# A change to a kernel

A Trainium2 kernel in raw Bass. Each change is traced through the code before it is run; then its result is given, and at the end why.

## The inputs

From the reference program:

~~~python
D_MODEL = 2048
BATCH = 1
SEQ = 256
DEPTH = 1
HEAD_DIM = 64
MIX_WIDTH = D_MODEL
A_WIDTH = MIX_WIDTH // 2
B_WIDTH = MIX_WIDTH - A_WIDTH
A_HEADS = A_WIDTH // HEAD_DIM
B_Q_HEADS = B_WIDTH // HEAD_DIM
B_KV_HEADS = max(1, B_Q_HEADS // 8)
B_GROUP = B_Q_HEADS // B_KV_HEADS
KV_B_WIDTH = B_KV_HEADS * HEAD_DIM
QKV_WIDTH = 3 * A_WIDTH + B_WIDTH + 2 * KV_B_WIDTH
DILATED_PATTERNS = ((128, 1), (512, 4), (2048, 16))
SWA_WINDOW = 128
BLOCK = 128
D_FF = ((8 * D_MODEL // 3 + 255) // 256) * 256
PLE_DIM = 256
ALIBI_MAX_BIAS = 8.0
EPS = 1e-6
kernel_name = 'hybrid_dilated_swa_macaron_layer'
_drawn_inputs = setup_inputs
def setup_inputs(seed: int = 0) -> dict:
    key = jax.random.key(seed)
    keys = jax.random.split(key, 32)
    ctr = [0]
    def nk():
        ctr[0] += 1
        return keys[ctr[0] - 1]
    def w(shape, fan_in):
        return jax.random.normal(nk(), (DEPTH,) + shape, jnp.float32) * (fan_in ** -0.5)
    def gain(n):
        return 1.0 + 0.05 * jax.random.normal(nk(), (DEPTH, n), jnp.float32)
    def small(shape, scale):
        return scale * jax.random.normal(nk(), (DEPTH,) + shape, jnp.float32)
    return {
        'x': jax.random.normal(nk(), (BATCH, SEQ, D_MODEL), jnp.float32),
        'p': jax.random.normal(nk(), (DEPTH, BATCH, SEQ, PLE_DIM), jnp.float32),
        'g_ffn1_pre': gain(D_MODEL),
        'w_ffn1_gate': w((D_MODEL, D_FF), D_MODEL),
        'w_ffn1_up': w((D_MODEL, D_FF), D_MODEL),
        'w_ffn1_down': w((D_FF, D_MODEL), D_FF),
        'g_ffn1_post': gain(D_MODEL),
        'g_mix_pre': gain(D_MODEL),
        'w_qkv': w((D_MODEL, QKV_WIDTH), D_MODEL),
        'b_qkv': small((QKV_WIDTH,), 0.02),
        'attn_sinks': small((B_KV_HEADS, B_GROUP), 1.0),
        'g_out_a': gain(A_WIDTH),
        'g_out_b': gain(B_WIDTH),
        'w_o': w((MIX_WIDTH, D_MODEL), MIX_WIDTH),
        'b_o': small((D_MODEL,), 0.02),
        'g_mix_post': gain(D_MODEL),
        'g_ffn2_pre': gain(D_MODEL),
        'w_ffn2_gate': w((D_MODEL, D_FF), D_MODEL),
        'w_ffn2_up': w((D_MODEL, D_FF), D_MODEL),
        'w_ffn2_down': w((D_FF, D_MODEL), D_FF),
        'g_ffn2_post': gain(D_MODEL),
        'g_ple_pre': gain(D_MODEL),
        'w_ple_gate': w((D_MODEL, D_MODEL), D_MODEL),
        'w_ple_proj': w((PLE_DIM, D_MODEL), PLE_DIM),
        'g_ple_post': gain(D_MODEL),
    }
def setup_inputs(seed=0):
    import zlib
    import numpy as np
    out = dict(_drawn_inputs(seed))
    spreads = {}
    factors = {'g_out_b': 2.67,
     'b_o': 4.583,
     'g_ffn2_pre': 2.939,
     'g_ffn2_post': 4.181,
     'g_ple_pre': 17.917,
     'g_out_a': 3.781,
     'g_ple_post': 3.139}
    for name, (base, spread) in spreads.items():
        noise = np.random.default_rng([zlib.crc32(name.encode()), seed]).standard_normal(out[name].shape)
        drawn = base * np.exp(spread * noise) if base else spread * noise
        out[name] = jnp.asarray(drawn.astype(out[name].dtype))
    for name, factor in factors.items():
        out[name] = (out[name] * factor).astype(out[name].dtype)
    return out
~~~

## The kernel

This version passes the check below. Parts that the changes do not touch are left out, as marked.

~~~python
from contextlib import ExitStack
import concourse.bass as bass
from concourse import mybir
F32 = mybir.dt.float32
F32R = mybir.dt.float32r
BF16 = mybir.dt.bfloat16
I32 = mybir.dt.int32
ALU = mybir.AluOpType
ACT = mybir.ActivationFunctionType
AX = mybir.AxisListType
P = 128
NB = 512
RING = 4
CPS = 2
EPS = 1e-6
HD = 64
WARM_1, WARM_2 = 6, 6
BIG = 1e30
VW = HD + 2
def layer_program(nc, x, p, g_ffn1_pre, w_ffn1_gate, w_ffn1_up, w_ffn1_down, g_ffn1_post,
                  g_mix_pre, w_qkv, b_qkv, attn_sinks, g_out_a, g_out_b, w_o, b_o, g_mix_post,
                  g_ffn2_pre, w_ffn2_gate, w_ffn2_up, w_ffn2_down, g_ffn2_post,
                  g_ple_pre, w_ple_gate, w_ple_proj, g_ple_post, out):
    _, S, D = x.shape
    F = w_ffn1_gate.shape[2]
    QKV = w_qkv.shape[2]
    PLE = p.shape[3]
    AW = g_out_a.shape[1]
    AH = AW // HD
    BH = attn_sinks.shape[1] * attn_sinks.shape[2]
    KVH = attn_sinks.shape[1]
    H = AH + BH
    T = S // P
    KC = D // P
    FC = F // P
    NBD = D // NB
    FB = F // NB
    CB = NB // P
    KS, FS = KC // CPS, FC // CPS
    QB, TAIL = QKV // NB, QKV % NB
    PC = PLE // P
# ... lines 42 to 46 left out
    S_QKV = S_DOWN1 + NBD * FS
    S_WO = S_QKV + (QB + 1) * KS
    S_FFN2 = S_WO + NBD * KS
    S_DOWN2 = S_FFN2 + 2 * KS * FB
    S_PROJ = S_DOWN2 + NBD * FS
    S_GATE = S_PROJ + NBD
    S_END = S_GATE + NBD * KS
    QH = 3 * AW
    KB = QH + BH * HD
    VB = KB + KVH * HD
    ZK, ZQ, ZKB = AW, 2 * AW, 2 * AW + BH * HD
    ZW = ZKB + KVH * HD
    QKV_BLOCKS = [(QH, NB), (KB, TAIL), (QH + NB, NB)] + [(part * AW + half * NB, NB)
                                                          for half in range(AW // NB) for part in range(3)]
    assert len(QKV_BLOCKS) == QB + 1 and sum(w for _, w in QKV_BLOCKS) == QKV
    B_QKV = 2 * FB + NBD
    B_WO = B_QKV + QB + 1
    B_FFN2 = B_WO + NBD
    B_PROJ = B_FFN2 + 2 * FB + NBD
    B_GATE = B_PROJ + NBD
    BPB = CB // CPS
    XU = KC // CPS
    U_X1 = 0
    U_H1 = U_X1 + XU
    U_MIX = U_H1 + BPB * FB
    U_O = U_MIX + XU
    U_X2 = U_O + XU
    U_H2 = U_X2 + XU
    U_P = U_H2 + BPB * FB
    U_PLE = U_P + 1
    UW = NB // BPB
    O_UNITS = list(range(XU // 2, XU)) + list(range(XU // 2))
    X_UNITS = list(range(XU))
    J_IN1, J_POST1, J_MIX, J_OB, J_OA, J_POSTM, J_IN2, J_POST2, J_PLE, J_POSTP = range(10)
    NJOB = 10
    OBLK = AW // NB
    squares = [T * (OBLK if j in (J_OA, J_OB) else NBD) for j in range(NJOB)]
    Q = [sum(squares[:j]) for j in range(NJOB + 1)]
    R_MIX, R_O, R_X2, R_PLE, R_OUT = (XU * k for k in range(5))
    CREDIT = 2
    PAIRS_B, PAIRS = BH // 2, H // 2
    NSLOT = (QB + 1) * KS
    L_KEYS = 2 * KS
    L_HEAD = L_KEYS + 2
    L_COUNT = L_KEYS + 4 * 5 + 3
    G_TAIL = (NSLOT - L_HEAD) // 2
    G_VALS = BH + AH // 2
    assert L_HEAD + 2 * (G_TAIL - 1) + 1 == NSLOT - 1 and G_TAIL - G_VALS < 4
    def slot_width(n):
        return TAIL if isinstance(n, int) and S_QKV + KS <= n < S_QKV + 2 * KS else NB
    def rows(w):
        return w[0].rearrange("(c p) n -> p c n", p=P)
    with ExitStack() as ctx:
        where = [(nc.sbuf_base + 127) // 128 * 128]
        def sb(name, shape, dt=F32):
            size = 4 if dt != BF16 else 2
            for d in shape[1:]:
                size *= d
            t = nc.alloc_sbuf_tensor_at(name, shape, dt, offset=where[0])
            where[0] += (size + 31) // 32 * 32
            return t
        def sem(name):
            return ctx.enter_context(nc.semaphore(name))
        raw = sb("raw", [P, RING, CPS, NB])
        w_high = sb("w_high", [P, RING, CPS, NB], F32R)
        w_rest = sb("w_rest", [P, RING, CPS, NB], F32R)
        x_high = sb("x_high", [P, KC, S], F32R)
        x_rest = sb("x_rest", [P, KC, S], F32R)
        resid = sb("resid", [P, T, D])
        branch = sb("branch", [P, T, D])
        silu_g = branch[:, 0, 0:T * NB].rearrange("p (t n) -> p t n", t=T)
        hidden = branch[:, 1, 0:T * NB].rearrange("p (t n) -> p t n", t=T)
        gain_row = sb("gain_row", [P, 2, NB])
        ident = sb("ident", [P, P])
        NG = 5
        G_FFN1, G_MIX, G_O, G_FFN2, G_PLE = (KC * k for k in range(NG))
        gain_T = sb("gain_T", [P, NG * KC])
        junk = sb("junk", [P, 2, NB], BF16)
        stat = sb("stat", [P, NJOB, T, NBD])
        ssum = sb("ssum", [P, NJOB, T])
        msq = sb("msq", [P, NJOB, T])
        rstd = sb("rstd", [P, NJOB, T])
        minus_half = sb("minus_half", [P, T])
        sinks = sb("sinks", [P, BH])
        spare = sb("spare", [P, 4])
        turns_from = where[0]
        h_high = sb("h_high", [P, FC, S], F32R)
        h_rest = sb("h_rest", [P, FC, S], F32R)
        turns_to = where[0]
        assert turns_to <= nc.sbuf_usable_end
        where[0] = turns_from
        z = sb("z", [P, T, ZW])
        bias_row = sb("bias_row", [P, QKV])
        vals = sb("vals", [P, T, AH + KVH, VW])
        k_swap = sb("k_swap", [P, T, KVH * HD])
        kb_T = sb("kb_T", [P, 2, S])
        qk_T = sb("qk_T", [P, 2, 2, S])
        dist_i = sb("dist_i", [P, 3 * P], I32)
# ... lines 145 to 150 left out
        score = sb("score", [P, 2, 3 * P])
        prob = sb("prob", [P, 2, 3 * P])
        PTR = 4
        prob_T = sb("prob_T", [P, PTR, 3 * P])
        peak = sb("peak", [P, 2, T])
        neg_peak = sb("neg_peak", [P, 2, T])
        neg_sinks = sb("neg_sinks", [P, BH])
        sink_e = sb("sink_e", [P, BH, T])
        denom = sb("denom", [P, 2 * T])
        assert where[0] <= turns_to
        where[0] = turns_from
        p_sb = sb("p_sb", [P, T, PLE])
        assert where[0] <= turns_from + CPS * S * 4
        p_high = sb("p_high", [P, PC, S], F32R)
        p_rest = sb("p_rest", [P, PC, S], F32R)
        emb = sb("emb", [P, T, D])
        ple_row = sb("ple_row", [P, D])
        sig = sb("sig", [P, T, NB])
        gated = sb("gated", [P, T, NB])
        assert where[0] <= turns_to
        where[0] = turns_from
        gain_in = sb("gain_in", [(NG - 1) * KC, P])
        gain1_in = sb("gain1_in", [KC, P])
        bank = [ctx.enter_context(nc.psum_tensor(f"bank{i}", [P, NB], F32)) for i in range(8)]
        acc = [bank[0:2], bank[2:4]]
        turn = bank[4:8]
        w_landed = [sem(f"w_landed{k}") for k in range(RING)]
        w_high_done, w_rest_done, w_used = sem("w_high_done"), sem("w_rest_done"), sem("w_used")
        x_landed = [sem(f"x_landed{k}") for k in range(XU)]
        gain1_landed, gains_landed = sem("gain1_landed"), sem("gains_landed")
        sinks_landed, p_landed = sem("sinks_landed"), sem("p_landed")
        row_landed = [sem("row_landed0"), sem("row_landed1")]
        bias_landed, mix_rows_landed = sem("bias_landed"), sem("mix_rows_landed")
        ple_row_landed, out_landed = sem("ple_row_landed"), sem("out_landed")
        pool_step, dve_step = sem("pool_step"), sem("dve_step")
        ident_ready, dist_ready = sem("ident_ready"), sem("dist_ready")
        gain_turned, gain_T_ready = sem("gain_turned"), sem("gain_T_ready")
        resid_ready = sem("resid_ready")
        turned = sem("turned")
        turn_high = sem("turn_high")
        turn_rest = sem("turn_rest")
        silu_ready, hidden_ready = sem("silu_ready"), sem("hidden_ready")
        squared, summed, rstd_ready = sem("squared"), sem("summed"), sem("rstd_ready")
# ... lines 194 to 202 left out
        def wait_prob_T(eng, h):
            if h < BH:
                eng.wait_ge(prob_T_b, h + 1)
            else:
                eng.wait_ge(prob_T_a, h - BH + 1)
        pair_bank, o_bank = bank[6], bank[7]
        def score_bank(g):
            return bank[0] if g > G_TAIL and (g - G_TAIL) % 2 else bank[4]
        def prob_bank(g):
            return bank[1] if g > G_TAIL and (g - G_TAIL) % 2 else bank[5]
        def blocks_for_pair(pr):
            if pr < PAIRS_B:
                return 2 if pr < PAIRS_B // 2 else 3
            return 5 if pr < (PAIRS_B + PAIRS) // 2 else 8
        def blocks_for_values(h):
            if h < BH:
                return 2
            return 6 if h < G_VALS else 9
        block = ctx.enter_context(nc.Block())
        @block.sync
        def _(sp):
            def load(n, k, src):
                if not (isinstance(n, int) and n < RING):
                    sp.wait_ge(w_rest_done, n - (RING - 1))
                sp.dma_start(raw[:, k, :, 0:src.shape[2]], src).then_inc(w_landed[k], 16)
            def load_block(n, w, slots, col, k0=0, s0=0, width=NB):
                v = rows(w)
                for s in range(s0, slots):
                    load(n + s, (k0 + s) % RING, v[:, CPS * s:CPS * s + CPS, bass.ds(col, width)])
            def ffn(n0, wg, wu, s0=0):
                load_block(n0, wg, KS, 0, s0=s0)
                load_block(n0 + KS, wu, KS, 0)
                with sp.Fori(1, FB) as i:
                    load_block(n0 + 2 * KS * i, wg, KS, NB * i)
                    load_block(n0 + KS + 2 * KS * i, wu, KS, NB * i)
            def down(n0, w, gain, blocks):
                with sp.Fori(0, NBD // 2) as j:
                    for h in range(2):
                        sp.wait_ge(branch_ready, CREDIT - 1 + blocks + 2 * j + h)
                        sp.dma_start(gain_row[:, h, :], gain[:, bass.ds(2 * NB * j + NB * h, NB)].to_broadcast([P, NB])
                                     ).then_inc(row_landed[h], 16)
                        load_block(n0 + FS * h + 2 * FS * j, w, FS, 2 * NB * j + NB * h, k0=FS * h)
            xv = x[0].rearrange("(t p) d -> p t d", p=P)
            for k in range(XU):
                sp.dma_start(resid[:, :, k * UW:(k + 1) * UW],
                             xv[:, :, k * UW:(k + 1) * UW]).then_inc(x_landed[k], 16)
                if k < RING or k % 2:
                    s = k if k < RING else RING + (k - RING) // 2
                    load(s, s % RING, rows(w_ffn1_gate)[:, CPS * s:CPS * s + CPS, 0:NB])
            ffn(S_FFN1, w_ffn1_gate, w_ffn1_up, RING + (XU - RING) // 2)
            down(S_DOWN1, w_ffn1_down, g_ffn1_post, 0)
            for i, (col, width) in enumerate(QKV_BLOCKS):
# ... lines 255 to 278 left out
            for nb in range(NBD):
                sp.wait_ge(resid_ready, R_OUT + BPB * (nb + 1))
                sp.dma_start(ov[:, :, nb * NB:(nb + 1) * NB],
                             resid[:, :, nb * NB:(nb + 1) * NB]).then_inc(out_landed, 16)
            sp.wait_ge(out_landed, 16 * NBD)
        @block.gpsimd
        def _(pool):
            steps = [0]
            def step(ins):
                steps[0] += 1
                ins.then_inc(pool_step, 1)
                pool.wait_ge(pool_step, steps[0])
            step(nc.gpsimd.memset(ident[:], 0.0))
            nc.gpsimd.affine_select(out=ident[:], in_=ident[:], compare_op=ALU.not_equal, fill=1.0,
                                    base=0, pattern=[[-1, P]], channel_multiplier=1).then_inc(ident_ready, 1)
            step(nc.gpsimd.memset(minus_half[:], -0.5))
            def factor(job):
                by = 4.0 if job in (J_POST1, J_POST2) else 1.0
                width = AW if job in (J_OA, J_OB) else D
                pool.wait_ge(summed, job + 1)
                step(nc.gpsimd.tensor_scalar(msq[:, job, :], ssum[:, job, :], by / width, by * EPS,
                                             ALU.mult, ALU.add))
                nc.gpsimd.tensor_tensor(rstd[:, job, :], msq[:, job, :], minus_half[:], ALU.pow
                                        ).then_inc(rstd_ready, 1)
            factor(J_IN1)
            factor(J_POST1)
            factor(J_MIX)
# ... lines 306 to 313 left out
            for job in (J_OB, J_OA, J_POSTM, J_IN2, J_POST2, J_PLE, J_POSTP):
                factor(job)
        @block.tensor
        def _(pe):
            def use_slot(n, k, high, rest, chunk, pair, first, last, width=NB):
                pe.wait_ge(w_rest_done, n + 1)
                for c in range(CPS):
                    for t in range(T):
                        o = pair[t][:, 0:width]
                        xh = high[:, chunk + c, t * P:(t + 1) * P]
                        xr = rest[:, chunk + c, t * P:(t + 1) * P]
                        nc.tensor.matmul(o, xh, w_high[:, k, c, 0:width], start=first and c == 0, stop=False)
                        nc.tensor.matmul(o, xh, w_rest[:, k, c, 0:width], start=False, stop=False)
                        ins = nc.tensor.matmul(o, xr, w_high[:, k, c, 0:width], start=False,
                                               stop=last and c == CPS - 1)
                ins.then_inc(w_used, 1)
            def turn_chunks(src, b):
                for c in range(CPS):
                    for t in range(T):
                        ins = nc.tensor.transpose(b[:, (c * T + t) * P:(c * T + t + 1) * P], src(t, c), ident[:])
                ins.then_inc(turned, 1)
            def turn_unit(src, u0, k, unit, sem_, need):
                pe.wait_ge(sem_, need)
                free = u0 + max(0, k - len(turn) + 1)
                if free:
                    pe.wait_ge(turn_rest, free)
                turn_chunks(lambda t, c: src(t, CPS * unit + c), turn[k % len(turn)])
            def lead_block(n0, b, u0, turn_k, units=X_UNITS, turned_before=0, width=NB):
                for k in range(turned_before, 2):
                    turn_k(k)
                for s in range(KS):
                    pe.wait_ge(turn_rest, u0 + s + 1)
                    use_slot(n0 + s, s % RING, x_high, x_rest, CPS * units[s], acc[b % 2], s == 0, s == KS - 1, width)
                    if s + 2 < KS and s + 2 >= turned_before:
                        turn_k(s + 2)
            def x_block(n0, b, units=X_UNITS, width=NB):
                for s in range(KS):
                    use_slot(n0 + s, s % RING, x_high, x_rest, CPS * units[s], acc[b % 2], s == 0, s == KS - 1, width)
            def resid_chunk(t, c):
                return resid[:, t, c * P:(c + 1) * P]
            def o_chunk(t, c):
                at = c * P if c < AW // P else ZQ + c * P - AW
                return z[:, t, at:at + P]
            def warm_up(times):
                for _ in range(times):
                    nc.tensor.matmul(bank[3][:, 0:P], ident[:], ident[:], start=True, stop=True)
            def turn_x(k):
                turn_unit(resid_chunk, U_X1, k, k, x_landed[k], 16)
                if k == 0:
                    pe.wait_ge(gain1_landed, 16)
                    nc.tensor.transpose(bank[2][:, 0:KC], gain1_in[:], ident[0:KC, 0:KC]).then_inc(gain_turned, 1)
                if k < 2:
                    warm_up(WARM_2)
            def turn_gains():
                pe.wait_ge(gains_landed, 16 * NG)
                pe.wait_ge(gain_T_ready, 1)
                n = (NG - 1) * KC
                nc.tensor.transpose(bank[2][:, 0:n], gain_in[0:n, :], ident[0:n, 0:n]).then_inc(gain_turned, 1)
            def ffn(n0, b0, u_x, u_h, f):
                even, odd = acc[b0 % 2], acc[(b0 + 1) % 2]
                def turn_hidden(i):
                    pe.wait_ge(hidden_ready, f * FB + i)
                    pe.wait_ge(turn_rest, u_h - BPB + BPB * i)
                    for j in range(BPB):
                        turn_chunks(lambda t, c: hidden[:, t, (CPS * j + c) * P:(CPS * j + c + 1) * P], turn[j])
                if f:
                    pe.wait_ge(biased, T * (NBD - 1))
                    lead_block(n0, b0, u_x, lambda k: turn_unit(resid_chunk, u_x, k, k, resid_ready, R_X2 + k + 1))
                    pe.wait_ge(biased, T * NBD)
                else:
                    lead_block(n0, b0, u_x, turn_x)
                    turn_gains()
                    pe.wait_ge(gain_T_ready, 2)
                x_block(n0 + KS, b0 + 1)
                with pe.Fori(1, FB) as i:
                    n = n0 + 2 * KS * i
                    pe.wait_ge(silu_ready, f * FB + i)
                    for s in range(KS):
                        use_slot(n + s, s % RING, x_high, x_rest, CPS * s, even, s == 0, s == KS - 1)
                        if s == 1:
                            turn_hidden(i)
                    pe.wait_ge(hidden_ready, f * FB + i)
                    for s in range(KS):
                        use_slot(n + KS + s, s % RING, x_high, x_rest, CPS * s, odd, s == 0, s == KS - 1)
                turn_hidden(FB)
            def down(n0, b0, u_h, f):
                pe.wait_ge(silu_ready, f * FB + FB)
                with pe.Fori(0, NBD // 2) as j:
                    for h in range(2):
                        pe.wait_ge(branch_ready, CREDIT - 1 + 2 * NBD * f + 2 * j + h)
                        for s in range(FS):
                            pe.wait_ge(turn_rest, u_h + s + 1)
                            use_slot(n0 + FS * h + s + 2 * FS * j, (FS * h + s) % RING, h_high, h_rest, CPS * s,
                                     acc[(b0 + h) % 2], s == 0, s == FS - 1)
            pe.wait_ge(ident_ready, 1)
            warm_up(WARM_1)
            ffn(S_FFN1, 0, U_X1, U_H1, 0)
            down(S_DOWN1, 2 * FB, U_H1, 0)
            def turn_shared_keys():
                pe.wait_ge(z_ready, 2)
                pe.wait_ge(swap_ready, 2 * T)
                pe.wait_ge(turn_rest, U_MIX + XU)
                for t in range(T):
                    nc.tensor.transpose(pair_bank[:, t * P:(t + 1) * P], z[:, t, ZKB:ZKB + P], ident[:])
                for t in range(T):
                    ins = nc.tensor.transpose(pair_bank[:, S + t * P:S + (t + 1) * P], k_swap[:, t, :], ident[:])
                ins.then_inc(pair_turned, 1)
            def turn_pair(pr):
# ... lines 422 to 426 left out
                for t in range(T):
                    ins = nc.tensor.transpose(pair_bank[:, t * P:(t + 1) * P], z[:, t, at:at + P], ident[:])
                if pr >= PAIRS_B:
                    for t in range(T):
                        ins = nc.tensor.transpose(pair_bank[:, S + t * P:S + (t + 1) * P],
                                                  z[:, t, ZK + at:ZK + at + P], ident[:])
                ins.then_inc(pair_turned, 1)
            def turn_count():
                pe.wait_ge(count_ready, 1)
                pe.wait_ge(pair_T_ready, 7)
                for c in range(3):
                    ins = nc.tensor.transpose(pair_bank[:, c * P:(c + 1) * P], count[:, c * P:(c + 1) * P], ident[:])
                ins.then_inc(count_turned, 1)
            def scores(g):
# ... lines 441 to 452 left out
                b = score_bank(g)
                nc.tensor.matmul(b[:, 0:S], q[:, P:S], k, start=True, stop=True)
                nc.tensor.matmul(b[:, S:S + P], q[:, 0:P], k[:, 0:P], start=True, stop=True).then_inc(scored, 1)
            def turn_prob(h):
                pe.wait_ge(prob_ready, h + 1)
                if h > G_TAIL:
                    if h > G_TAIL + 1:
                        wait_prob_T(pe, h - 2)
                elif h:
                    wait_prob_T(pe, h - 1)
                for c in range(3):
                    ins = nc.tensor.transpose(prob_bank(h)[:, c * P:(c + 1) * P],
                                              prob[:, h % 2, c * P:(c + 1) * P], ident[:])
                ins.then_inc(prob_turned, 1)
            def weigh(h):
                wait_prob_T(pe, h)
                pe.wait_ge(z_ready, blocks_for_values(h))
                pe.wait_ge(ones_ready, 1)
                if h % 2 == 0 and h:
                    pe.wait_ge(o_ready, h // 2)
                v = AH + h // (BH // KVH) if h < BH else h - BH
                w = prob_T[:, h % PTR, :]
                o = [o_bank[:, (h % 2 * T + t) * VW:(h % 2 * T + t + 1) * VW] for t in range(T)]
                nc.tensor.matmul(o[1], w[:, 0:P], vals[:, 0, v, :], start=True, stop=False)
                nc.tensor.matmul(o[1], w[:, P:2 * P], vals[:, 1, v, :], start=False, stop=True)
                nc.tensor.matmul(o[0], w[:, 2 * P:3 * P], vals[:, 0, v, :], start=True, stop=True
                                 ).then_inc(weighed, 1)
            def turn_mix(k):
                turn_unit(resid_chunk, U_MIX, k, k, resid_ready, R_MIX + k + 1)
            turn_mix(0)
            turn_mix(1)
            for L in range(NSLOT):
                i, s = divmod(L, KS)
                if i == 0:
                    pe.wait_ge(turn_rest, U_MIX + s + 1)
                if i >= 2 and s == 0:
                    pe.wait_ge(z_ready, i - 1)
                use_slot(S_QKV + L, s % RING, x_high, x_rest, CPS * s, acc[(B_QKV + i) % 2], s == 0, s == KS - 1,
                         QKV_BLOCKS[i][1])
                if L + 2 < XU:
                    turn_mix(L + 2)
                g = (L - L_HEAD) // 2
                if L == L_KEYS:
                    turn_shared_keys()
                elif L >= L_HEAD and L % 2 == 0:
                    if 0 < g <= G_VALS:
                        weigh(g - 1)
                    scores(g)
                elif L > L_KEYS:
                    if g >= 0:
                        turn_prob(g)
# ... lines 504 to 515 left out
            def turn_o(k):
                turn_unit(o_chunk, U_O, k, O_UNITS[k], resid_ready, R_O + k + 1)
            pe.wait_ge(o_ready, PAIRS)
            lead_block(S_WO, B_WO, U_O, turn_o, O_UNITS)
            for nb in range(1, NBD):
                if nb >= 2:
                    pe.wait_ge(biased, T * (nb - 1))
                x_block(S_WO + KS * nb, B_WO + nb, O_UNITS)
            ffn(S_FFN2, B_FFN2, U_X2, U_H2, 1)
            down(S_DOWN2, B_FFN2 + 2 * FB, U_H2, 1)
            def turn_ple(k):
                turn_unit(resid_chunk, U_PLE, k, k, resid_ready, R_PLE + k + 1)
            pe.wait_ge(p_landed, 16)
            pe.wait_ge(turn_rest, U_P)
            turn_chunks(lambda t, c: p_sb[:, t, c * P:(c + 1) * P], turn[len(turn) - 1])
            pe.wait_ge(turn_rest, U_PLE)
            for nb in range(NBD):
                if nb < 2:
# ... lines 534 to 541 left out
            for nb in range(1, NBD):
                if nb == 1:
                    pe.wait_ge(emb_ready, NBD)
                else:
                    pe.wait_ge(sig_ready, T * (nb - 1))
                x_block(S_GATE + KS * nb, B_GATE + nb)
        @block.scalar
        def _(act):
            def high(n, k):
                if isinstance(n, int) and n >= S_END:
                    return
                act.wait_ge(w_landed[k], 4 * n - 4 * k + 16)
                if not (isinstance(n, int) and n < RING):
                    act.wait_ge(w_used, n - (RING - 1))
                width = slot_width(n)
                nc.scalar.copy(w_high[:, k, :, 0:width], raw[:, k, :, 0:width]).then_inc(w_high_done, 1)
            def ahead(n, s0, count_, k0=0):
                for s in range(s0, s0 + count_):
                    high(n + s + RING, (k0 + s) % RING)
            def square(q, src, job, t, b):
                if not (isinstance(q, int) and q < 2):
                    act.wait_ge(squared, q - 1)
                nc.scalar.activation(junk[:, t % 2, :], src, ACT.Square, accum_out=stat[:, job, t, b]
                                     ).then_inc(squared, 1)
            def col(b):
                return slice(b, b + 1)
            def blk(b):
                return slice(b * NB, (b + 1) * NB)
            def x_unit(u0, k, unit, gain):
                act.wait_ge(turned, u0 + k + 1)
                for c in range(CPS):
                    ch = CPS * unit + c
                    ins = nc.scalar.activation(x_high[:, ch, :], turn[k % len(turn)][:, c * S:(c + 1) * S],
                                               ACT.Copy, scale=gain_T[:, gain + ch:gain + ch + 1])
                ins.then_inc(turn_high, 1)
            def square_resid(job, nb):
                for t in range(T):
                    square(Q[job] + T * nb + t, resid[:, t, blk(nb)], job, t, col(nb))
            def boundary(u0, gain, n0, job):
                act.wait_ge(gain_T_ready, 2)
                for k in range(XU):
                    x_unit(u0, k, k, gain)
                    if k >= RING:
                        high(n0 + k, k % RING)
                    if k % BPB == 1:
                        square_resid(job, k // BPB)
            def ffn(n0, b0, u_h, job):
                def silu(i):
                    act.wait_ge(w_used, n0 + KS + 2 * KS * i)
                    for t in range(T):
                        ins = nc.scalar.activation(silu_g[:, t, :], acc[b0 % 2][t][:], ACT.Silu,
                                                   scale=rstd[:, job, t:t + 1])
                    ins.then_inc(silu_ready, 1)
                def hidden_high(i):
                    for j in range(BPB):
                        act.wait_ge(turned, u_h - BPB + j + 1 + BPB * i)
                        nc.scalar.copy(h_high[:, bass.ds(CB * i - CB + CPS * j, CPS), :],
                                       turn[j][:].rearrange("p (c s) -> p c s", c=CPS)).then_inc(turn_high, 1)
                ahead(n0, KS - RING, RING - 1)
                act.wait_ge(rstd_ready, job + 1)
                silu(0)
                ahead(n0, KS - 1, KS + 1)
                with act.Fori(1, FB) as i:
                    n = n0 + 2 * KS * i
                    ahead(n, 0, 3)
                    hidden_high(i)
                    ahead(n, 3, KS - 4)
                    silu(i)
                    ahead(n, KS - 1, KS + 1)
                hidden_high(FB)
            def down(n0, b0, job):
                for nb in range(NBD):
                    n = n0 + FS * nb
                    ahead(n, 0, FS - 1, FS * nb)
                    act.wait_ge(w_used, n + FS)
                    for t in range(T):
                        square(Q[job] + T * nb + t, acc[(b0 + nb) % 2][t][:], job, t, col(nb))
                    ahead(n, FS - 1, 1, FS * nb)
            act.dma_start(gain1_in[:], g_ffn1_pre[0].rearrange("(c p) -> c p", p=P)).then_inc(gain1_landed, 16)
            act.wait_ge(ident_ready, 1)
            nc.scalar.activation(spare[:, 2:3], ident[:, 0:1], ACT.Silu)
            act.wait_ge(x_landed[0], 16)
            for n, g in enumerate((g_mix_pre, None, g_ffn2_pre, g_ple_pre)):
                for src, at in [(g_out_a, 0), (g_out_b, AW // P)] if g is None else [(g, 0)]:
                    v = src[0].rearrange("(c p) -> c p", p=P)
                    act.dma_start(gain_in[n * KC + at:n * KC + at + v.shape[0], :], v).then_inc(gains_landed, 16)
            act.dma_start(sinks[:], attn_sinks.rearrange("a k g -> a (k g)").to_broadcast([P, BH])
                          ).then_inc(sinks_landed, 16)
            act.wait_ge(gain_T_ready, 1)
            for k in range(XU):
                x_unit(U_X1, k, k, G_FFN1)
                high(k, k % RING)
                if k % BPB == 1:
                    square_resid(J_IN1, k // BPB)
            ffn(S_FFN1, 0, U_H1, J_IN1)
            down(S_DOWN1, 2 * FB, J_POST1)
            boundary(U_MIX, G_MIX, S_QKV, J_MIX)
            def pair_out(pr):
                act.wait_ge(pair_turned, pr + 2)
                if pr >= 2:
                    act.wait_ge(scored, 2 * pr - 2)
                n = 1 if pr < PAIRS_B else 2
                nc.scalar.copy(qk_T[:, pr % 2, 0:n, :], pair_bank[:, 0:n * S].rearrange("p (n s) -> p n s", n=n)
                               ).then_inc(pair_T_ready, 1)
            def exps(g):
                act.wait_ge(peak_ready, g + 1)
                if g >= 2:
                    act.wait_ge(prob_turned, g - 1)
                nc.scalar.activation(prob[:, g % 2, 0:S], score[:, g % 2, 0:S], ACT.Exp,
                                     bias=neg_peak[:, g % 2, 1:2], scale=HD ** -0.5)
                if g < BH:
                    nc.scalar.activation(sink_e[:, g, :], neg_peak[:, g % 2, :], ACT.Exp, bias=sinks[:, g:g + 1])
                nc.scalar.activation(prob[:, g % 2, S:S + P], score[:, g % 2, S:S + P], ACT.Exp,
                                     bias=neg_peak[:, g % 2, 0:1], scale=HD ** -0.5).then_inc(prob_ready, 1)
            def prob_T_out(h):
                act.wait_ge(prob_turned, h + 1)
                if h >= PTR:
                    act.wait_ge(weighed, h - PTR + 1)
                nc.scalar.copy(prob_T[:, h % PTR, :], prob_bank(h)[:, 0:3 * P]).then_inc(prob_T_b, 1)
            def square_o(job, b, t):
                at = (ZQ if job == J_OB else 0) + b * NB
                square(Q[job] + T * b + t, z[:, t, at:at + NB], job, t, col(b))
            act.wait_ge(sinks_landed, 16)
            for L in range(NSLOT):
                if L >= KS - RING:
                    high(S_QKV + L + RING, L % RING)
                g = (L - L_HEAD) // 2
                if L == L_KEYS:
# ... lines 670 to 691 left out
            for t in range(T):
                square_o(J_OA, 1, t)
            for k in range(XU):
                x_unit(U_O, k, O_UNITS[k], G_O)
                if k >= RING:
                    high(S_WO + k, k % RING)
            for nb in range(NBD):
                n = S_WO + KS * nb
                ahead(n, 0 if nb else KS - RING, KS - 1 if nb else RING - 1)
                for t in range(T):
                    act.wait_ge(biased, T * nb + t + 1)
                    square(Q[J_POSTM] + T * nb + t, branch[:, t, blk(nb)], J_POSTM, t, col(nb))
                ahead(n, KS - 1, 1)
            boundary(U_X2, G_FFN2, S_FFN2, J_IN2)
            ffn(S_FFN2, B_FFN2, U_H2, J_IN2)
            down(S_DOWN2, B_FFN2 + 2 * FB, J_POST2)
            act.wait_ge(turned, U_P + 1)
            nc.scalar.copy(p_high[:].rearrange("p c s -> p (c s)"), turn[len(turn) - 1][:]).then_inc(turn_high, 1)
            act.dma_start(ple_row[:], g_ple_post[:, :].to_broadcast([P, D])).then_inc(ple_row_landed, 16)
            for nb in range(NBD):
# ... lines 712 to 714 left out
                ins.then_inc(emb_ready, 1)
                high(S_GATE + nb, nb)
                if nb >= 2:
                    x_unit(U_PLE, nb - 2, nb - 2, G_PLE)
            for k in range(2, XU):
                x_unit(U_PLE, k, k, G_PLE)
                if k >= RING:
                    high(S_GATE + k, k % RING)
            for nb in range(NBD):
                square_resid(J_PLE, nb)
            for nb in range(NBD):
                n = S_GATE + KS * nb
# ... lines 727 to 740 left out
        def _(dve):
            steps = [0]
            def step(ins):
                steps[0] += 1
                ins.then_inc(dve_step, 1)
                dve.wait_ge(dve_step, steps[0])
            def rest(n, k):
                if isinstance(n, int) and n >= S_END:
                    return
                dve.wait_ge(w_high_done, n + 1)
                width = slot_width(n)
                nc.vector.tensor_tensor(w_rest[:, k, :, 0:width], raw[:, k, :, 0:width],
                                        w_high[:, k, :, 0:width].bitcast(F32), ALU.subtract).then_inc(w_rest_done, 1)
            def ahead(n, s0, count_, k0=0):
                for s in range(s0, s0 + count_):
                    rest(n + s + RING, (k0 + s) % RING)
            def blk(b):
                return slice(b * NB, (b + 1) * NB)
            def reduce(job):
                dve.wait_ge(squared, Q[job + 1])
                nc.vector.reduce_sum(ssum[:, job, :], stat[:, job, :, 0:squares[job] // T], axis=AX.X
                                     ).then_inc(summed, 1)
            def x_rest_unit(u0, k, unit, gain):
                dve.wait_ge(turn_high, u0 + k + 1)
                for c in range(CPS):
                    ch = CPS * unit + c
                    ins = nc.vector.scalar_tensor_tensor(
                        out=x_rest[:, ch, :], in0=turn[k % len(turn)][:, c * S:(c + 1) * S],
                        scalar=gain_T[:, gain + ch:gain + ch + 1], in1=x_high[:, ch, :].bitcast(F32),
                        op0=ALU.mult, op1=ALU.subtract)
                ins.then_inc(turn_rest, 1)
            def add_branch(job):
                def update(k):
                    at = slice(k * UW, (k + 1) * UW)
                    for t in range(T):
                        ins = nc.vector.scalar_tensor_tensor(out=resid[:, t, at], in0=branch[:, t, at],
                                                             scalar=rstd[:, job, t:t + 1], in1=resid[:, t, at],
                                                             op0=ALU.mult, op1=ALU.add)
                    ins.then_inc(resid_ready, 1)
                return update
            def boundary(u0, gain, n0, update):
                dve.wait_ge(gain_T_ready, 2)
                update(0)
                for k in range(XU):
                    if k + 1 < XU:
                        update(k + 1)
                    x_rest_unit(u0, k, k, gain)
                    if k >= RING:
                        rest(n0 + k, k % RING)
            def ffn(n0, b0, u_h, job, f):
                def gate_up(i):
                    dve.wait_ge(w_used, n0 + 2 * KS + 2 * KS * i)
                    dve.wait_ge(silu_ready, f * FB + 1 + i)
                    for t in range(T):
                        ins = nc.vector.scalar_tensor_tensor(out=hidden[:, t, :], in0=acc[(b0 + 1) % 2][t][:],
                                                             scalar=rstd[:, job, t:t + 1], in1=silu_g[:, t, :],
                                                             op0=ALU.mult, op1=ALU.mult)
                    ins.then_inc(hidden_ready, 1)
                def hidden_rest(i):
                    for j in range(BPB):
                        chunks = bass.ds(CB * i - CB + CPS * j, CPS)
                        dve.wait_ge(turn_high, u_h - BPB + j + 1 + BPB * i)
                        nc.vector.tensor_tensor(h_rest[:, chunks, :], turn[j][:].rearrange("p (c s) -> p c s", c=CPS),
                                                h_high[:, chunks, :].bitcast(F32), ALU.subtract).then_inc(turn_rest, 1)
                ahead(n0, KS - RING, KS + RING - 1)
                dve.wait_ge(rstd_ready, job + 1)
                gate_up(0)
                ahead(n0, 2 * KS - 1, 1)
                with dve.Fori(1, FB) as i:
                    n = n0 + 2 * KS * i
                    ahead(n, 0, 3)
                    hidden_rest(i)
                    ahead(n, 3, 2 * KS - 4)
                    gate_up(i)
                    ahead(n, 2 * KS - 1, 1)
                hidden_rest(FB)
            def down(n0, b0, job, f):
                for nb in range(NBD):
                    n = n0 + FS * nb
                    ahead(n, 0, FS - 1, FS * nb)
                    dve.wait_ge(row_landed[nb % 2], 16 * (2 * f + nb // 2 + 1))
                    for t in range(T):
                        if nb == NBD - 1 and t == T - 1:
                            reduce(job)
                        dve.wait_ge(squared, Q[job] + T * nb + t + 1)
                        ins = nc.vector.tensor_tensor(branch[:, t, blk(nb)], acc[(b0 + nb) % 2][t][:],
                                                      gain_row[:, nb % 2, :], ALU.mult)
                    ins.then_inc(branch_ready, 1)
                    ahead(n, FS - 1, 1, FS * nb)
                dve.wait_ge(branch_ready, CREDIT + (2 * f + 1) * NBD)
                dve.wait_ge(rstd_ready, job + 1)
            nc.vector.memset(spare[:, 0:1], 0.0).then_inc(branch_ready, CREDIT)
            dve.wait_ge(gain_turned, 1)
            nc.vector.tensor_copy(gain_T[:, 0:KC], bank[2][:, 0:KC]).then_inc(gain_T_ready, 1)
            dve.wait_ge(gain_T_ready, 1)
            for k in range(XU):
                x_rest_unit(U_X1, k, k, G_FFN1)
                rest(k, k % RING)
            dve.wait_ge(gain_turned, 2)
            nc.vector.tensor_copy(gain_T[:, KC:NG * KC], bank[2][:, 0:(NG - 1) * KC]).then_inc(gain_T_ready, 1)
            reduce(J_IN1)
            ffn(S_FFN1, 0, U_H1, J_IN1, 0)
            down(S_DOWN1, 2 * FB, J_POST1, 0)
            boundary(U_MIX, G_MIX, S_QKV, add_branch(J_POST1))
            reduce(J_MIX)
            def project_out(i):
                col, width = QKV_BLOCKS[i]
                dve.wait_ge(w_used, S_QKV + KS * (i + 1))
                if col < 2 * AW:
                    parts = [(0, width, col, None)]
                elif col < QH:
                    parts = [(0, width, None, (col - 2 * AW) // HD)]
                elif col < KB:
                    parts = [(0, width, ZQ + col - QH, None)]
                else:
                    parts = [(0, VB - KB, ZKB, None), (VB - KB, width, None, AH)]
                for at, to, dst, head in parts:
                    for t in range(T):
                        src, b = acc[(B_QKV + i) % 2][t][:, at:to], bias_row[:, col + at:col + to]
                        if head is None:
                            o = z[:, t, dst:dst + to - at]
                        else:
                            o = vals[:, t, head:head + (to - at) // HD, 0:HD]
                            src = src.rearrange("p (h d) -> p h d", d=HD)
                            b = b.rearrange("p (h d) -> p h d", d=HD)
                        ins = nc.vector.scalar_tensor_tensor(out=o, in0=src, scalar=rstd[:, J_MIX, t:t + 1], in1=b,
                                                             op0=ALU.mult, op1=ALU.add)
                ins.then_inc(z_ready, 1)
            def table_b():
                dve.wait_ge(dist_ready, 2)
                step(nc.vector.tensor_copy(dist[:], dist_i[:]))
                step(nc.vector.tensor_scalar(dist_b[:], dist[:], 0.0, BIG, ALU.is_lt, ALU.mult))
                step(nc.vector.tensor_scalar(count[:], dist[:], float(P), BIG, ALU.is_ge, ALU.mult))
                step(nc.vector.tensor_tensor(dist_b[:], dist_b[:], count[:], ALU.add))
                step(nc.vector.tensor_tensor(dist_b[:], dist_b[:], dist[:], ALU.add))
                dve.wait_ge(sinks_landed, 16)
                step(nc.vector.tensor_scalar(neg_sinks[:], sinks[:], -1.0, None, ALU.mult))
            def table_near():
                step(nc.vector.tensor_scalar(count[:], dist[:], float(P), None, ALU.is_le))
            def table_dilated(dil):
                step(nc.vector.tensor_scalar(bits[:], dist_i[:], dil - 1, None, ALU.bitwise_and))
                step(nc.vector.tensor_copy(dist_a[:], bits[:]))
                step(nc.vector.scalar_tensor_tensor(out=count[:], in0=dist_a[:], scalar=0.0, in1=count[:],
                                                    op0=ALU.is_equal, op1=ALU.add))
            def table_count():
                nc.vector.scalar_tensor_tensor(out=count[:], in0=dist[:], scalar=0.0, in1=count[:],
                                               op0=ALU.is_ge, op1=ALU.mult).then_inc(count_ready, 1)
                dve.wait_ge(count_ready, 1)
            def table_a():
                step(nc.vector.tensor_scalar(dist_a[:], count[:], 0.0, BIG, ALU.is_equal, ALU.mult))
                step(nc.vector.tensor_tensor(dist_a[:], dist_a[:], dist[:], ALU.add))
# ... lines 892 to 909 left out
            def prob_T_out(h):
                dve.wait_ge(prob_turned, h + 1)
                dve.wait_ge(weighed, h - PTR + 1)
                nc.vector.tensor_tensor(prob_T[:, h % PTR, :], prob_bank(h)[:, 0:3 * P], count_T[:], ALU.mult
                                        ).then_inc(prob_T_a, 1)
# ... lines 915 to 930 left out
            def scale_o(k):
                unit = O_UNITS[k]
                job = J_OA if unit < XU // 2 else J_OB
                at = unit * UW if unit < XU // 2 else ZQ - AW + unit * UW
                for t in range(T):
                    ins = nc.vector.tensor_scalar(z[:, t, at:at + UW], z[:, t, at:at + UW], rstd[:, job, t:t + 1],
                                                  None, ALU.mult)
                ins.then_inc(resid_ready, 1)
            for L in range(NSLOT):
# ... lines 940 to 967 left out
                if L == L_HEAD + 2 * BH + 6 + 2 * T * OBLK:
                    dve.wait_ge(rstd_ready, J_OB + 1)
                    dve.wait_ge(o_ready, PAIRS_B)
                    for k in range(XU // 2):
                        scale_o(k)
                if s == KS - 1:
# ... lines 974 to 998 left out
            def gain_mix(nb, last):
                for t in range(T):
                    if last and t == T - 1:
                        reduce(J_POSTM)
                    dve.wait_ge(squared, Q[J_POSTM] + T * nb + t + 1)
                    ins = nc.vector.tensor_tensor(branch[:, t, blk(nb)], branch[:, t, blk(nb)],
                                                  bias_row[:, D + nb * NB:D + (nb + 1) * NB], ALU.mult)
                ins.then_inc(branch_ready, 1)
# ... lines 1007 to 1027 left out
            nc.vector.tensor_tensor(p_rest[:].rearrange("p c s -> p (c s)"), turn[len(turn) - 1][:],
                                    p_high[:].rearrange("p c s -> p (c s)").bitcast(F32), ALU.subtract
                                    ).then_inc(turn_rest, 1)
            for k in range(XU):
                if k + 1 < XU:
# ... lines 1033 to 1060 left out
_OUT = (1, 256, 2048)
def kernel(**inputs):
# ... lines 1063 to 1067 left out
    for name, value in inputs.items():
        a = _np.ascontiguousarray(value)
        arrays[f"in_{name}"] = a
        args[name] = nc.dram_tensor(f"in_{name}", a.shape, mybir.dt.from_np(a.dtype), kind="ExternalInput").ap()
    out = nc.dram_tensor("out_h", _OUT, F32, kind="ExternalOutput").ap()
# ... lines 1073 to 1076 left out
~~~

## The check

Each version is built for the chip and then run in the instruction-level simulator with its race detector on. The run must end, and the outputs must be finite and agree with the reference within bounds. A version can fail by a data race, a semaphore race, a deadlock, NaN or inf, wrong values, a read of memory that it has not written, or a refusal by the build. The simulator fills memory that was never written with NaN and refuses most reads of bytes that still belong to an earlier tile. The race detector takes semaphore waits and drains, with what follows from them, as order. Queue order serves between TensorE's matmuls and transposes, except in the row-tile case below; on another engine it does not order a compute instruction's write after an earlier compute instruction's read, whatever the distance. It also counts as data races, when nothing orders them, two engines on one PSUM bank and 32-partition quadrant, reads included; two matmuls from different row tiles of one tiling mode into one bank and quadrant; and two Pool instructions in which different Q7 cores both read or both write the same 16 partitions, the cores being counted from each operand's start partition. A wait on an engine's compute instruction covers its earlier compute instructions. Most reads of SBUF or PSUM bytes last written under another tensor's name are refused, padding included.

## Change 1, to the kernel above

~~~diff
--- before.py
+++ after.py
@@ -120,6 +120,7 @@
         ident = sb("ident", [P, P])
         NG = 5
         G_FFN1, G_MIX, G_O, G_FFN2, G_PLE = (KC * k for k in range(NG))
+        gain_in = branch[0:(NG - 1) * KC, 0, T * NB:T * NB + P]
         gain_T = sb("gain_T", [P, NG * KC])
         junk = sb("junk", [P, 2, NB], BF16)
         stat = sb("stat", [P, NJOB, T, NBD])
@@ -169,7 +170,6 @@
         gated = sb("gated", [P, T, NB])
         assert where[0] <= turns_to
         where[0] = turns_from
-        gain_in = sb("gain_in", [(NG - 1) * KC, P])
         gain1_in = sb("gain1_in", [KC, P])
         bank = [ctx.enter_context(nc.psum_tensor(f"bank{i}", [P, NB], F32)) for i in range(8)]
         acc = [bank[0:2], bank[2:4]]
@@ -366,9 +366,9 @@
                     warm_up(WARM_2)
             def turn_gains():
                 pe.wait_ge(gains_landed, 16 * NG)
-                pe.wait_ge(gain_T_ready, 1)
+                pe.wait_ge(turn_rest, U_X1 + XU)
                 n = (NG - 1) * KC
-                nc.tensor.transpose(bank[2][:, 0:n], gain_in[0:n, :], ident[0:n, 0:n]).then_inc(gain_turned, 1)
+                nc.tensor.transpose(turn[3][:, 0:n], gain_in, ident[0:n, 0:n]).then_inc(gain_turned, 1)
             def ffn(n0, b0, u_x, u_h, f):
                 even, odd = acc[b0 % 2], acc[(b0 + 1) % 2]
                 def turn_hidden(i):
@@ -382,9 +382,10 @@
                     pe.wait_ge(biased, T * NBD)
                 else:
                     lead_block(n0, b0, u_x, turn_x)
+                    pe.wait_ge(gain_T_ready, 1)
+                x_block(n0 + KS, b0 + 1)
+                if not f:
                     turn_gains()
-                    pe.wait_ge(gain_T_ready, 2)
-                x_block(n0 + KS, b0 + 1)
                 with pe.Fori(1, FB) as i:
                     n = n0 + 2 * KS * i
                     pe.wait_ge(silu_ready, f * FB + i)
@@ -620,19 +621,18 @@
             act.dma_start(gain1_in[:], g_ffn1_pre[0].rearrange("(c p) -> c p", p=P)).then_inc(gain1_landed, 16)
             act.wait_ge(ident_ready, 1)
             nc.scalar.activation(spare[:, 2:3], ident[:, 0:1], ACT.Silu)
-            act.wait_ge(x_landed[0], 16)
+            act.wait_ge(gain_T_ready, 1)
+            for k in range(XU):
+                x_unit(U_X1, k, k, G_FFN1)
+                high(k, k % RING)
+                if k % BPB == 1:
+                    square_resid(J_IN1, k // BPB)
             for n, g in enumerate((g_mix_pre, None, g_ffn2_pre, g_ple_pre)):
                 for src, at in [(g_out_a, 0), (g_out_b, AW // P)] if g is None else [(g, 0)]:
                     v = src[0].rearrange("(c p) -> c p", p=P)
                     act.dma_start(gain_in[n * KC + at:n * KC + at + v.shape[0], :], v).then_inc(gains_landed, 16)
             act.dma_start(sinks[:], attn_sinks.rearrange("a k g -> a (k g)").to_broadcast([P, BH])
                           ).then_inc(sinks_landed, 16)
-            act.wait_ge(gain_T_ready, 1)
-            for k in range(XU):
-                x_unit(U_X1, k, k, G_FFN1)
-                high(k, k % RING)
-                if k % BPB == 1:
-                    square_resid(J_IN1, k // BPB)
             ffn(S_FFN1, 0, U_H1, J_IN1)
             down(S_DOWN1, 2 * FB, J_POST1)
             boundary(U_MIX, G_MIX, S_QKV, J_MIX)
@@ -805,6 +805,9 @@
                 ahead(n0, KS - RING, KS + RING - 1)
                 dve.wait_ge(rstd_ready, job + 1)
                 gate_up(0)
+                if not f:
+                    dve.wait_ge(gain_turned, 2)
+                    nc.vector.tensor_copy(gain_T[:, KC:NG * KC], turn[3][:, 0:(NG - 1) * KC]).then_inc(gain_T_ready, 1)
                 ahead(n0, 2 * KS - 1, 1)
                 with dve.Fori(1, FB) as i:
                     n = n0 + 2 * KS * i
@@ -836,8 +839,6 @@
             for k in range(XU):
                 x_rest_unit(U_X1, k, k, G_FFN1)
                 rest(k, k % RING)
-            dve.wait_ge(gain_turned, 2)
-            nc.vector.tensor_copy(gain_T[:, KC:NG * KC], bank[2][:, 0:(NG - 1) * KC]).then_inc(gain_T_ready, 1)
             reduce(J_IN1)
             ffn(S_FFN1, 0, U_H1, J_IN1, 0)
             down(S_DOWN1, 2 * FB, J_POST1, 0)
~~~

### Trace

1. The diff, hunk by hunk.
 - `gain_in` becomes a view `branch[0:(NG - 1) * KC, 0, T * NB:T * NB + P]`.
 - Its own SBUF tensor goes, so `gain1_in` moves down to `turns_from`.
 - `turn_gains` waits on `turn_rest` instead of `gain_T_ready`, and transposes into `turn[3]` instead of `bank[2]`.
 - PE `ffn`, f=0: waits `gain_T_ready` 1, runs the up `x_block`, then calls `turn_gains`; the wait for `gain_T_ready` 2 goes.
 - ACT: the `x_landed[0]` wait goes, and the gain and sinks DMAs move behind the eight `x_unit`/`high` trips.
 - DVE: the second `gain_T` copy moves after `gate_up(0)` in `ffn` and reads `turn[3]`.

2. Numbers: KC=16, T=2, NB=512, NBD=4, CPS=2, XU=8, CB=4, BPB=2, KS=8. D_FF=5632, so FB=11. U_H1=8 and U_MIX=8+22=30. `turn = bank[4:8]`, so `turn[3]` is bank 7. The view covers partitions 0-63, row t=0, columns 1024-1151.

3. Does the view touch bytes in use? `silu_g` is `branch[:, 0, 0:1024]` and `hidden` is `branch[:, 1, 0:1024]`, both clear of 1024-1151 in row 0. The first writer of those columns among the FFN code is DVE `down`, nb=2, t=0: `branch[:, t, blk(nb)]`, columns 1024-1535. Before it, DVE passed `dve.wait_ge(gain_turned, 2)`, which the PE transpose raises after reading the view and after `pe.wait_ge(gains_landed, 16 * NG)`. Both the old read and the DMA writes therefore precede the overwrite.

4. Who fills the view before its read, and under what name? The DMAs write rows 0-15 (mix), 16-23 (out_a), 24-31 (out_b), 32-47 (ffn2) and 48-63 (ple). That is five DMAs, 16 each, total 80 = 16*NG, and all 64 rows are filled. The writes and the read both go through `branch`. The Trainium skill's DMA page says that only the full increment means the data landed; 80 is the full sum of all five, so no partial mix meets the wait.

5. Operand legality. The transpose takes a [64,128] fp32 input starting at partition 0, identity [64,64], and output `turn[3][:, 0:64]` of [128,64], 256 bytes inside one bank. Dropping the middle index leaves partition plus unit-step columns. DVE copies one PSUM input into `gain_T[:, 16:80]`, 64 columns each side. `gain_in` is built after `NG`, `KC` and `branch` exist. All shapes agree.

6. Is bank 7 free when the gain transpose writes it? Units k=3 and k=7 of the lead block use `turn[k % 4]` = bank 7. ACT reads unit 7 and raises `turn_high` to 8; DVE waits `turn_high` 8, reads unit 7 and raises `turn_rest` to 8. The new `pe.wait_ge(turn_rest, U_X1 + XU)` asks for 8, hence both readers are done.

7. Who writes bank 7 next, while DVE may still read it? `turn_hidden` uses `turn[j]` for j=0,1, banks 4 and 5. `turn_mix(0..2)` uses banks 4-6. `turn_mix(3)` uses bank 7, with `free = 30 + max(0, 3-4+1) = 30`. Count 30 of `turn_rest` comes from `hidden_rest(11)`, issued on DVE after the moved copy, and a wait on an engine's compute instruction covers its earlier compute instructions. The copy and the overwrite are ordered even though PE no longer waits for `gain_T_ready` 2.

8. The removed `gain_T_ready` 2 wait also guarded bank 2 against `x_block(n0 + KS, b0 + 1)`, which writes `acc[1]`, banks 2 and 3. Bank 2 now has only the first gain read, `tensor_copy(gain_T[:, 0:KC], bank[2]...)`. `pe.wait_ge(gain_T_ready, 1)` stands before that `x_block`, so no bank 2 collision arises. While DVE runs `gate_up(0)` on banks 2 and 3, `turn_gains` writes bank 7 and the first Fori trip writes banks 0 and 1. The trip's odd half waits `hidden_ready` 1.

9. Could the new order deadlock? DVE before the copy: `ahead(n0, 4, 11)` does rests 8 to 18, then `gate_up(0)` waits `w_used` 16 and `silu_ready` 1. PE reaches `w_used` 16 with weights 8-15 and no gain wait. ACT supplies highs 8, 9, 10, then `silu(0)` at `w_used` 8, then highs 11-19; high 18 needs `w_used` 15, reachable from rest 14. PE next needs `gains_landed` 80, from DMAs that ACT issued before `ffn`, then raises `gain_turned` to 2. DVE copies and does rest 19. The first Fori gate block can use rests 16-18 meanwhile and gets 19 afterwards. A middle trip, i=5, contains no gain instruction, and neither does the last, i=10.

10. Does ACT lose data ordering with `x_landed[0]` gone? Its `resid` reads are in `square_resid`, after `turned` k+1. At k=1, `turned` 2 follows PE waits on `x_landed[0]` and `x_landed[1]`, covering columns 0-511. At k=7, units 6 and 7 cover 1536-2047. That path carries the same order. ACT's loop starts on `gain_T_ready` 1, raised from `gain_turned` 1, independent of the delayed DMAs.

11. Users of the later gains: both `boundary` functions open with `wait_ge(gain_T_ready, 2)`. On ACT this holds `x_unit` at U_MIX; on DVE it covers the same-engine read after write. The copy fills columns 16-79, while the first-FFN reads use 0-15, with no overlap. `gain_T_ready` has only the two DVE increments, 1 then 2, in order. For f=1 the `if not f` guard skips the copy.

12. `gain1_in` now shares its bytes with the start of `h_high`. First `h_high` write is ACT `hidden_high(1)`; ACT already waited `gain_T_ready` 1, which follows the PE read of `gain1_in`. `gain1_in` is filled by its own DMA and read after `gain1_landed`. The later sinks DMA still precedes its readers through `sinks_landed`.

13. Deciding lines are not among the left-out parts; bank 7 as `o_bank` starts only in the QKV phase, after `turn_rest` 30. The riskiest new access is the transpose into bank 7 with the late DVE read, closed in front by `pe.wait_ge(turn_rest, U_X1 + XU)` and behind by the `turn_rest` 30 wait in `turn_unit`. No fault was found, so the forecast is a pass.

Verdict before the run: it passes the check (chance of passing: 93 in 100).

### Result

The version passed the check.

## Why change 1 passed

A near version failed with a data race:

~~~text
RaceCondition: Single-core race (core 0)
WRITE(h_high_67) without proper synchronization with prior op WRITE(gain_in_97) that updates gains_landed to 16, but this WRITE only waited on gains_landed >= 0. The prior op is SDMA packets on HWDGE queue of Activation (qActDynamicHW) engines 0,1,2,3,4,5,6,7,8,9,10,11,12,13,14,15 (#1 on engine 0).
Prior Instruction I-6761 : ACT DMACopy out=[dt.float32@gain_in_97_set:[[128, 16], [1, 128]]] in=[dt.float32@in_g_mix_pre_set:[[128, 16], [1, 128]]] queue=qActDynamicHW mode=Copy oob_is_err=True cce_op=AluOpType.bypass single_packet=False ant_dge_precooked=True  update:S[gains_landed]+=16
[cut]
~~~

From that version to this one (the hunks that bear on the fault; 2 others are left out):

~~~diff
--- before.py
+++ after.py
@@ -121,4 +121,5 @@
         NG = 5
         G_FFN1, G_MIX, G_O, G_FFN2, G_PLE = (KC * k for k in range(NG))
+        gain_in = branch[0:(NG - 1) * KC, 0, T * NB:T * NB + P]
         gain_T = sb("gain_T", [P, NG * KC])
         junk = sb("junk", [P, 2, NB], BF16)
@@ -170,5 +171,4 @@
         assert where[0] <= turns_to
         where[0] = turns_from
-        gain_in = sb("gain_in", [(NG - 1) * KC, P])
         gain1_in = sb("gain1_in", [KC, P])
         bank = [ctx.enter_context(nc.psum_tensor(f"bank{i}", [P, NB], F32)) for i in range(8)]
@@ -384,4 +385,6 @@
                     pe.wait_ge(gain_T_ready, 1)
                 x_block(n0 + KS, b0 + 1)
+                if not f:
+                    turn_gains()
                 with pe.Fori(1, FB) as i:
                     n = n0 + 2 * KS * i
@@ -478,5 +481,4 @@
             def turn_mix(k):
                 turn_unit(resid_chunk, U_MIX, k, k, resid_ready, R_MIX + k + 1)
-            turn_gains()
             turn_mix(0)
             turn_mix(1)
@@ -804,4 +806,7 @@
                 dve.wait_ge(rstd_ready, job + 1)
                 gate_up(0)
+                if not f:
+                    dve.wait_ge(gain_turned, 2)
+                    nc.vector.tensor_copy(gain_T[:, KC:NG * KC], turn[3][:, 0:(NG - 1) * KC]).then_inc(gain_T_ready, 1)
                 ahead(n0, 2 * KS - 1, 1)
                 with dve.Fori(1, FB) as i:
~~~

The weak spot was the lifetime of `gain_in`. Five DMAs fill it, and its bytes must stay untouched until they have landed and PE has read them.

In the near version `gain_in` lay at `turns_from`, on the bytes of `h_high`, while `turn_gains()` stood before `turn_mix(0)`, after the first FFN. The message shows the result: a write of `h_high_67` that had waited only for `gains_landed >= 0`, against the DMA from `in_g_mix_pre`. The message does not print the writing instruction; it is likely the ACT copy in `hidden_high`.

Here two things differ. `gain_in` is columns 1024-1151 of `branch` row 0, beside `silu_g` (0-1023), and no longer under `h_high`. `turn_gains()` also runs before the Fori loop. DVE passes `dve.wait_ge(gain_turned, 2)` before `down` first writes those columns, at `blk(2)`. PE signals that count only after `pe.wait_ge(gains_landed, 16 * NG)`, which is 80.

By the code, the early call alone would also put the DMAs before `hidden_high(1)`, which waits for `turned` 9. The new place alone, with the late call, would leave the `blk(2)` write unordered. Neither half was run.

The deciding rule is the Trainium skill's DMA page: data has landed only at the full semaphore increment. The message applies the same rule.

On a chip. No chip run of this version is shown, and a pass in the simulator leaves that open.

The trace in hindsight. The forecast was right. Steps 3 and 4 decided it: `blk(2)` begins at column 1024, DVE has passed `gain_turned` 2 by then, and five DMAs at 16 make 80. Step 9's "no gain wait" is loose: `pe.wait_ge(gain_T_ready, 1)` stands before that `x_block`, as step 8 says, and is met by the first copy. Step 12 tested the `h_high` overlap for `gain1_in`, but the trace never said that the old `gain_in` lay on the same bytes, which is the pair in the near version's message. Step 9 takes `S_FFN1` as 0; its definition is not printed, though the lead loops' `high(k, k % RING)` and `rest(k, k % RING)` agree with it. The simulator pass settles the doubts on bank 7, on the late copy and on deadlock for the checker only.

To carry over. When a DMA-filled buffer is overlaid on another tensor and its load or its read moves later, find the first write to the shared bytes and check that its engine has already waited, directly or through the reader's signal, for the full DMA count, and that the reader's read is ordered before that write too.
